# A change to a kernel

A Trainium2 kernel in Tile for eight cores. Each change is traced through the code before it is run; then its result is given, and at the end why.

## The inputs

From the reference program:

~~~python
D_MODEL = 1024
BATCH = 1
SEQ = 256
DEPTH = 2
N_META = 16
HEAD_DIM = 64
N_Q_HEADS = 8
N_KV_HEADS = 2
GROUP = N_Q_HEADS // N_KV_HEADS
ATTN_WIDTH = N_Q_HEADS * HEAD_DIM
KV_WIDTH = N_KV_HEADS * HEAD_DIM
WINDOW = 128
BLOCK = 128
CONV_CH = D_MODEL // 2
CONV_WIDTH = 31
N_BUCKETS = 32
MAX_DISTANCE = 128
D_FF = 2816
N_EXPERTS = 8
TOP_K = 2
D_EXPERT = 1408
N_DENSE = (DEPTH + 1) // 2
N_MOE = DEPTH // 2
ALPHA = (2 * DEPTH) ** 0.25
BETA = (8 * DEPTH) ** -0.25
LN_EPS = 1e-5
Q_END = ATTN_WIDTH
K_END = Q_END + KV_WIDTH
V_END = K_END + KV_WIDTH
GLU_END = V_END + 2 * CONV_CH
GA_END = GLU_END + D_MODEL
GC_END = GA_END + D_MODEL
IN_WIDTH = GC_END
kernel_name = "hybrid_swa_conformer_moe_deepnorm"
_drawn_inputs = setup_float32
def setup_float32(seed: int = 0) -> dict:
    key = jax.random.key(0)
    ks = iter(jax.random.split(key, 32))
    n = lambda shape, s: jax.random.normal(next(ks), shape, jnp.float32) * s
    D = D_MODEL
    return {
        "x": n((BATCH, SEQ, D), 1.0),
        "meta_tokens": n((N_META, D), 1.0),
        "emb_ln_g": 1.0 + n((D,), 0.02),
        "emb_ln_b": n((D,), 0.02),
        "rel_bias": n((N_BUCKETS, N_Q_HEADS), 0.5),
        "w_in": n((DEPTH, D, IN_WIDTH), D ** -0.5),
        "conv_dw": n((DEPTH, CONV_WIDTH, CONV_CH), CONV_WIDTH ** -0.5),
        "conv_b": n((DEPTH, CONV_CH), 0.02),
        "conv_ln_g": 1.0 + n((DEPTH, CONV_CH), 0.02),
        "conv_ln_b": n((DEPTH, CONV_CH), 0.02),
        "sinks": n((DEPTH, N_Q_HEADS), 0.5),
        "w_attn_proj": n((DEPTH, ATTN_WIDTH, D), ATTN_WIDTH ** -0.5),
        "w_conv_proj": n((DEPTH, CONV_CH, D), CONV_CH ** -0.5),
        "w_out": n((DEPTH, D, D), BETA * D ** -0.5),
        "ln1_g": 1.0 + n((DEPTH, D), 0.02),
        "ln1_b": n((DEPTH, D), 0.02),
        "ffn_w_gate": n((N_DENSE, D, D_FF), D ** -0.5),
        "ffn_w_up": n((N_DENSE, D, D_FF), D ** -0.5),
        "ffn_w_down": n((N_DENSE, D_FF, D), BETA * D_FF ** -0.5),
        "router": n((N_MOE, D, N_EXPERTS), D ** -0.5),
        "moe_w_gate": n((N_MOE, N_EXPERTS, D, D_EXPERT), D ** -0.5),
        "moe_w_up": n((N_MOE, N_EXPERTS, D, D_EXPERT), D ** -0.5),
        "moe_w_down": n((N_MOE, N_EXPERTS, D_EXPERT, D), BETA * D_EXPERT ** -0.5),
        "ln2_g": 1.0 + n((DEPTH, D), 0.02),
        "ln2_b": n((DEPTH, D), 0.02),
    }
def setup_float32(seed=0):
    import zlib
    import numpy as np
    out = dict(_drawn_inputs(seed))
    spreads = {}
    factors = {'conv_b': 4.655, 'conv_ln_g': 14.124, 'conv_ln_b': 14.635, 'sinks': 8.0, 'rel_bias': 2.727}
    for name, (base, spread) in spreads.items():
        noise = np.random.default_rng([zlib.crc32(name.encode()), seed]).standard_normal(out[name].shape)
        drawn = base * np.exp(spread * noise) if base else spread * noise
        out[name] = __import__('jax').numpy.asarray(drawn.astype(out[name].dtype))
    for name, factor in factors.items():
        out[name] = (out[name] * factor).astype(out[name].dtype)
    return out
def setup_inputs():
    return {k: jnp.asarray(v).astype(jnp.bfloat16) for k, v in setup_float32(0).items()}
~~~

## The kernel

This version passes the check below.

~~~python
import math
import ml_dtypes
import numpy as np
import concourse.bass as bass
from concourse import mybir
BF = mybir.dt.bfloat16
F32 = mybir.dt.float32
I32 = mybir.dt.int32
AF = mybir.ActivationFunctionType
OP = mybir.AluOpType
AX = mybir.AxisListType
G8 = [list(range(8))]
ALPHA = float((2 * 2) ** 0.25)
EPS = 1e-5
MASK = -30000.0
ORDER = "212101110101120221111010100100010101110001011110000010110001011100000011001000110100100010010111110100100111101000111011000110001000101010011001011011101111"
ALL = ("core_a", "core_b", "hbm")
def input_shard_spec():
    return {
        "rel_bias": (None, ALL),
        "conv_dw": (None, None, ALL),
        "conv_b": (None, ALL),
        "conv_ln_g": (None, ALL),
        "conv_ln_b": (None, ALL),
        "sinks": (None, ALL),
        "w_attn_proj": (None, None, ALL),
        "w_conv_proj": (None, None, ALL),
        "w_out": (None, ALL, None),
        "ffn_w_gate": (None, None, ALL),
        "ffn_w_up": (None, None, ALL),
        "ffn_w_down": (None, ALL, None),
        "moe_w_gate": (None, ALL, None, None),
        "moe_w_up": (None, ALL, None, None),
        "moe_w_down": (None, ALL, None, None),
    }
def _bucket(d):
    n = np.maximum(d, 0)
    nf = np.maximum(n, 1).astype(np.float32)
    large = 16 + (np.log(nf / np.float32(16)) / np.float32(np.log(128 / 16)) * 16).astype(np.int32)
    return np.where(n < 16, n, np.minimum(large, 31))
def _onehot():
    j = np.arange(256)
    jm = np.arange(144)
    dists = [127 - j, 255 - j, 143 - jm, 271 - jm]
    banded = [True, True, False, False]
    cols = []
    for d, banded_ in zip(dists, banded):
        m = np.zeros((33, len(d)), np.float32)
        b = _bucket(d)
        bad = ((d < 0) | (d >= 128)) if banded_ else np.zeros(len(d), bool)
        for i in range(len(d)):
            m[32 if bad[i] else b[i], i] = 1.0
        cols.append(m)
    return np.concatenate(cols, 1)
def kernel(tc, ins, outs):
    nc = tc.nc
    from contextlib import ExitStack
    with ExitStack() as es:
        cp = es.enter_context(tc.tile_pool(name="const", bufs=1))
        wp = es.enter_context(tc.tile_pool(name="wts", bufs=1))
        sp = es.enter_context(tc.tile_pool(name="work", bufs=1))
        gp = es.enter_context(tc.tile_pool(name="gath", bufs=1))
        pp = es.enter_context(tc.tile_pool(name="ps", bufs=4, space=bass.MemoryType.PSUM))
        dp = es.enter_context(tc.tile_pool(name="dram", bufs=1, space=bass.MemoryType.DRAM))
        _Kernel(nc, tc, ins, outs, cp, wp, sp, gp, pp, dp).run()
class _Kernel:
    def __init__(self, nc, tc, ins, outs, cp, wp, sp, gp, pp, dp):
        self.nc, self.tc, self.ins, self.outs = nc, tc, ins, outs
        self.cp, self.wp, self.sp, self.gp, self.pp, self.dp = cp, wp, sp, gp, pp, dp
        self.ncoll = 0
    def mm_ps(self, g):
        return self.pp.tile([128, 512], F32, tag=f"mm{g}", bufs=2, name="mm")
    def st_ps(self, g):
        return self.pp.tile([128, 512], F32, tag=f"st{g}", bufs=1, name="st")
    def tp_ps(self, g, n):
        return self.pp.tile([128, n], BF, tag=f"tp{g}", bufs=1, name="tp")
    def wk(self, g, shape, dt, name, tag=None):
        return self.sp.tile(shape, dt, name=name, tag=(tag or name) + str(g))
    def rsqrt(self, out, x, a, e, p=slice(0, 128)):
        nc = self.nc
        nc.scalar.activation(out, x.bitcast(I32), AF.Exp, scale=self.seed_scale, bias=self.seedb[p])
        nc.vector.tensor_tensor(a, out, out, OP.mult)
        nc.vector.tensor_tensor(e, a, x, OP.mult)
        nc.vector.tensor_scalar(a, e, 0.375, -1.25, OP.mult, OP.add)
        nc.vector.tensor_tensor(a, a, e, OP.mult)
        nc.vector.scalar_tensor_tensor(out, a, 1.875, out, OP.add, OP.mult)
    def sig2(self, out, t, x):
        self.nc.vector.scalar_tensor_tensor(out, t, 1.0, x, OP.add, OP.mult)
    def coll(self, src, dst, inc_kw, feed=0):
        tc = self.tc
        self.ncoll += 1
        with tc.collective(
            replica_groups=G8, shared_outs=[dst], sems=1, stream=f"x{self.ncoll}"
        ) as cc:
            (r,) = cc.sems
            inc = cc.remote_dma_broadcast_einops(dst, src, remote_sem=r, **inc_kw)
            trig = cc.last_trigger
            cc.wait_inc(r, inc, acquire=[dst])
        while self.lazy and feed > 0:
            size, fn = self.lazy.pop(0)
            feed -= size
            d = fn()
            tc.add_manual_dep(
                d.ins, trig.ins.name,
                mybir.DependencyInfo(mybir.DependencyClass.Sync, mybir.DependencyReason.DATA),
                reason="weights behind the exchange",
            )
    def allgather(self, src, dims, dt, name, tag, feed):
        e = self.gp.tile([128, 8] + dims, dt, name=name, tag=tag)
        self.coll(src, e[:].rearrange("p r a b -> p r (a b)") if len(dims) == 2 else e[:],
                  dict(repeat="R p f -> S p R f"), feed)
        return e
    def interleave(self, gens):
        free = {}
        step = 0
        live = [[t, i, gen, None] for i, (t, gen) in enumerate(gens)]
        while live:
            ready = [e for e in live if e[1] == int(ORDER[step])] if step < len(ORDER) else [e for e in live if e[3] is None or e[3] in self.flags]
            e = min(ready, key=lambda e: (max(e[0], self.flags.get(e[3], 0.0)) + 1.5 * (e[1] == 1), e[1]))
            step += 1
            now = max(e[0], self.flags.get(e[3], 0.0))
            e[3] = None
            self.now = now
            try:
                spec = next(e[2])
            except StopIteration:
                live.remove(e)
                continue
            for eng, cost in spec:
                if eng == "W":
                    e[3] = cost
                elif eng == "F":
                    self.flags[cost] = now
                elif eng == "L":
                    now += cost
                else:
                    now = max(now, free.get(eng, 0.0)) + cost
                    free[eng] = now
                    now += 0.15
            e[0] = now
    def load_consts(self):
        nc, ins, cp, sp = self.nc, self.ins, self.cp, self.sp
        bf = ml_dtypes.bfloat16
        eye = np.eye(128, dtype=np.float32)
        i64 = np.concatenate([np.eye(64), np.eye(64)], 0).astype(np.float32)
        packed = np.concatenate([eye[::-1], i64], 1).astype(bf)
        idc = nc.inline_tensor(eye.astype(bf), name="id_const")
        pk = nc.inline_tensor(np.ascontiguousarray(packed), name="pk_const")
        oh = nc.inline_tensor(np.ascontiguousarray(_onehot().astype(bf)), name="oh_const")
        xa = sp.tile([128, 1024], BF, name="xa", tag="gt0")
        xm = sp.tile([16, 1024], BF, name="xm", tag="part0")
        xb = sp.tile([128, 1024], BF, name="xb", tag="gt1")
        self.xs = [xa, xm, xb]
        idt = cp.tile([128, 128], BF, name="idt")
        nc.scalar.preload_act_table_set("exp_and_others")
        rb = cp.tile([33, 1], BF, name="rb")
        nc.vector.memset(rb[:], MASK)
        ohs = sp.tile([33, 800], BF, name="ohs", tag="mact1")
        ve = cp.tile([16, 128], BF, name="ve")
        put = nc.sync.dma_start
        put(out=xa[:], in_=ins["x"][0, 0:128])
        put(out=xm[:], in_=ins["meta_tokens"][:, :])
        put(out=idt[:], in_=idc[:, :])
        put(out=rb[0:32, :], in_=ins["rel_bias"][:, :])
        put(out=ohs[:], in_=oh[:, :])
        put(out=ve[0:8, :], in_=ins["emb_ln_g"].rearrange("(k p) -> k p", p=128))
        put(out=ve[8:16, :], in_=ins["emb_ln_b"].rearrange("(k p) -> k p", p=128))
        put(out=xb[:], in_=ins["x"][0, 128:256])
        self.ident = idt[:]
        self.ve = ve
        small = nc.gpsimd.dma_start
        self.seed_scale = -0.5 * math.log(2.0) / 2**23
        self.seedb = cp.tile([128, 1], F32, name="seedb")
        nc.vector.memset(self.seedb[:], 0.5 * math.log(2.0) * (127 - 0.043))
        self.ones = cp.tile([128, 128], BF, name="ones")
        nc.vector.memset(self.ones[:], 1.0)
        self.avg = cp.tile([128, 128], BF, name="avg")
        nc.vector.memset(self.avg[:], 1.0 / 1024)
        self.cavg = cp.tile([128, 1], BF, name="cavg")
        nc.vector.memset(self.cavg[:], 1.0 / 512)
        self.pk = cp.tile([128, 192], BF, name="pk")
        small(out=self.pk[:], in_=pk[:, :])
        self.rev = self.pk[:, 0:128]
        self.i64 = self.pk[:, 128:192]
        dws = []
        for l in range(2):
            d = cp.tile([16, 128], BF, name=f"dwr{l}")
            nc.vector.memset(d[:], 0.0)
            dws.append(d)
        def dwload(l):
            small(out=dws[l][0:15, :], in_=ins["conv_dw"][l, 0:30].rearrange("(a b) c -> a (b c)", b=2))
            small(out=dws[l][15:16, 0:64], in_=ins["conv_dw"][l, 30:31])
        dwload(0)
        self.vt = cp.tile([96, 128], BF, name="vt")
        nc.vector.memset(self.vt[:], 0.0)
        self.snk = cp.tile([1, 2], BF, name="snk")
        def vecload():
            small(out=self.snk[:], in_=ins["sinks"].rearrange("a b -> b a"))
            row = 64
            for nm in ("conv_b", "conv_ln_g", "conv_ln_b"):
                small(out=self.vt[row:row + 2, 64:128], in_=ins[nm][:, :])
                row += 2
            row = 0
            for nm in ("ln1_g", "ln1_b", "ln2_g", "ln2_b"):
                small(out=self.vt[row:row + 16, :], in_=ins[nm].rearrange("l (k p) -> (l k) p", p=128))
                row += 16
            dwload(1)
        self.vecload = vecload
        self.consts2 = (dws, ohs, rb)
    def bias_consts(self):
        nc, cp, sp = self.nc, self.cp, self.sp
        dws, ohs, rb = self.consts2
        gv = cp.tile([1, 800], BF, name="gv")
        for o, n in ((0, 512), (512, 288)):
            ps = self.st_ps(1)
            nc.tensor.matmul(ps[0:1, 0:n], lhsT=rb[:], rhs=ohs[:, o:o + n], start=True, stop=True)
            nc.scalar.copy(gv[:, o:o + n], ps[0:1, 0:n])
        gd = self.dp.tile([1, 800], BF, name="gd")
        nc.scalar.dma_start(out=gd[:], in_=gv[:])
        self.gd = gd
        self.vecload()
    def hank_load(self):
        gd = self.gd
        self.hank = self.cp.tile([128, 288], BF, name="hank")
        for so, n, st, do in ((0, 128, 256, 0), (512, 16, 144, 256)):
            base = gd[0:1, so:so + n]
            src = bass.AP(tensor=base.tensor, offset=base.offset, ap=[[1, 128], [st, 2], [1, n]])
            self.nc.scalar.dma_start(out=self.hank[:, do:do + 2 * n].rearrange("p (a b) -> p a b", a=2), in_=src)
    def bias_mats(self):
        nc, cp = self.nc, self.cp
        ps = self.st_ps(1)
        nc.tensor.matmul(ps[:, 0:288], lhsT=self.rev, rhs=self.hank[:], start=True, stop=True)
        self.bm = [cp.tile([128, 144], BF, name="bm0"), cp.tile([128, 272], BF, name="bm1")]
        nc.scalar.copy(self.bm[0][:, 0:16], ps[:, 256:272])
        nc.scalar.copy(self.bm[0][:, 16:144], ps[:, 0:128])
        nc.scalar.copy(self.bm[1][:, 0:16], ps[:, 272:288])
        nc.scalar.copy(self.bm[1][:, 16:144], ps[:, 128:256])
        nc.scalar.copy(self.bm[1][:, 144:272], ps[:, 0:128])
    def vec_consts(self):
        nc, cp = self.nc, self.cp
        ps = self.tp_ps(1, 96)
        nc.tensor.transpose(ps[:, 0:96], self.vt[:], self.ident[0:96, 0:96])
        self.vec = cp.tile([128, 96], F32, name="vec")
        nc.vector.tensor_copy(self.vec[:], ps[:, 0:96])
        self.cvh = cp.tile([128, 4], F32, name="cvh")
        nc.vector.tensor_scalar(self.cvh[:], self.vec[:, 66:70], 0.5, None, OP.mult)
        self.avec = cp.tile([128, 64], F32, name="avec")
        nc.vector.tensor_scalar(self.avec[:], self.vec[:, 0:64], ALPHA, None, OP.mult)
    def conv_consts(self, l):
        nc, cp = self.nc, self.cp
        dws, _, _ = self.consts2
        ps = self.tp_ps(1, 16)
        nc.tensor.transpose(ps[:, 0:16], dws[l][:], self.ident[0:16, 0:16])
        col = cp.tile([128, 16], F32, name=f"dwc{l}")
        nc.vector.tensor_scalar(col[:], ps[:, 0:16], 0.5, None, OP.mult)
        dg = cp.tile([128, 16, 64], BF, name=f"diag{l}")
        nc.gpsimd.tensor_tensor(
            dg[:],
            self.i64.unsqueeze(1).broadcast_to([128, 16, 64]),
            col[:].unsqueeze(2).broadcast_to([128, 16, 64]),
            OP.mult,
        )
        self.diag.append(dg)
    def load_weights(self):
        nc, tc, ins, wp = self.nc, self.tc, self.ins, self.wp
        pid = nc.sync.partition_id()
        kv = pid // 4
        self.win, self.wac, self.wo = [], [], []
        dma = nc.sync.dma_start
        self.lazy = []
        def later(size, out, in_):
            self.lazy.append((size, lambda: dma(out=out, in_=in_)))
        chain = []
        def now(size, out, in_):
            d = dma(out=out, in_=in_)
            if len(chain) >= 4:
                tc.add_manual_dep(
                    d.ins, chain[-4].ins.name,
                    mybir.DependencyInfo(mybir.DependencyClass.Sync, mybir.DependencyReason.DATA),
                    reason="short weight queue",
                )
            chain.append(d)
        def win(l, put):
            t = wp.tile([128, 8, 576], BF, name=f"win{l}")
            src = ins["w_in"][l].rearrange("(k p) f -> p k f", p=128)
            o = 0
            for st, n in ((pid * 64 + 768, 64), (pid * 64 + 1280, 64), (kv * 64 + 512, 64), (kv * 64 + 640, 64),
                          (pid * 64, 64), (pid * 128 + 1792, 128), (pid * 128 + 2816, 128)):
                put(n * 2 / 128 * 0.73, t[:, :, o:o + n], src[:, :, bass.ds(st, n)])
                o += n
            self.win.append(t)
        def proj(l, put):
            t = wp.tile([128, 8, 128], BF, name=f"wac{l}")
            put(0.73, t[0:64], ins["w_attn_proj"][l].rearrange("(r d) f -> d r f", d=64))
            put(0.73, t[64:128], ins["w_conv_proj"][l].rearrange("(r d) f -> d r f", d=64))
            self.wac.append(t)
            t = wp.tile([128, 1, 1024], BF, name=f"wo{l}")
            put(0.75, t[:, 0], ins["w_out"][l])
            self.wo.append(t)
        win(0, now)
        proj(0, now)
        self.fg = wp.tile([128, 8, 384], BF, name="fg")
        self.fu = wp.tile([128, 8, 384], BF, name="fu")
        self.fd = wp.tile([128, 3, 1024], BF, name="fd")
        for t, nm in ((self.fg, "ffn_w_gate"), (self.fu, "ffn_w_up")):
            nc.vector.memset(t[:, :, 352:384], 0.0)
            src = ins[nm][0].rearrange("(k p) f -> p k f", p=128)
            for k in (0, 4):
                now(1.09, t[:, k:k + 4, 0:352], src[:, k:k + 4])
        nc.vector.memset(self.fd[96:128, 2, :], 0.0)
        now(1.59, self.fd[:, 0:2, :], ins["ffn_w_down"][0, 0:256].rearrange("(k p) f -> p k f", p=128))
        now(0.6, self.fd[0:96, 2, :], ins["ffn_w_down"][0, 256:352])
        win(1, now)
        proj(1, later)
        self.rt = wp.tile([128, 8, 8], BF, name="rt")
        now(0.1, self.rt[:], ins["router"][0].rearrange("(k p) e -> p k e", p=128))
        self.mg = wp.tile([128, 8, 1408], BF, name="mg")
        self.mu = wp.tile([128, 8, 1408], BF, name="mu")
        self.md = wp.tile([128, 11, 1024], BF, name="md")
        for k in range(8):
            for t, nm in ((self.mg, "moe_w_gate"), (self.mu, "moe_w_up")):
                src = ins[nm][0, 0].rearrange("(k p) f -> p k f", p=128)
                later(1.09, t[:, k:k + 1], src[:, k:k + 1])
        src = ins["moe_w_down"][0, 0].rearrange("(k p) f -> p k f", p=128)
        for k in range(11):
            later(0.8, self.md[:, k:k + 1], src[:, k:k + 1])
    def startup(self):
        nc, gp, cp = self.nc, self.gp, self.cp
        xa, xm, xb = self.xs
        vps = self.tp_ps(1, 96)
        nc.tensor.transpose(vps[:, 0:16], self.ve[:], self.ident[0:16, 0:16])
        vec = self.vece = cp.tile([128, 16], F32, name="vece")
        for g, T in ((0, 144), (1, 128)):
            self.h[g] = gp.tile([128, 8, T], BF, name=f"hin{g}", tag=f"eQ{g}")
        mv = cp.tile([128, 2, 3], F32, name="mv")
        rs = cp.tile([128, 4, 3], F32, name="ers")
        nc.vector.memset(mv[:], 1.0)
        junk = self.wk(1, [128, 1024], BF, "junk", tag="part")
        bs = self.wk(0, [128, 2, 6], F32, "bs")
        def act_stats(x, n, i):
            nc.scalar.activation(junk[0:n], x[0:n], AF.Copy, scale=1.0 / 1024, accum_out=mv[0:n, 0, i:i + 1])
            nc.scalar.activation(junk[0:n], x[0:n], AF.Square, scale=1.0 / 32, accum_out=rs[0:n, 3, i:i + 1])
        def var(n, i):
            nc.vector.tensor_tensor(rs[0:n, 2, i:i + 1], mv[0:n, 0, i:i + 1], mv[0:n, 0, i:i + 1], OP.mult)
            nc.vector.tensor_tensor(mv[0:n, 1, i:i + 1], rs[0:n, 3, i:i + 1], rs[0:n, 2, i:i + 1], OP.subtract)
        def norm(x, n, i):
            nc.vector.tensor_scalar(x[0:n, :], x[0:n, :], mv[0:n, 0, i:i + 1], rs[0:n, 1, i:i + 1], OP.subtract, OP.mult)
        def tp4(x, n, k, ps):
            for j in range(4):
                nc.tensor.transpose(ps[:, j * n:j * n + n], x[0:n, (k + j) * 128:(k + j + 1) * 128], self.ident[0:n, 0:n])
        def evac(g, c0, kk, ps, act):
            o = self.h[g][:, kk, c0:c0 + 128]
            src = ps[:, (kk % 4) * 128:(kk % 4) * 128 + 128]
            if act:
                nc.scalar.activation(o, src, AF.Identity, bias=vec[:, 8 + kk:9 + kk], scale=vec[:, kk:kk + 1])
            else:
                nc.vector.tensor_scalar(o, src, vec[:, kk:kk + 1], vec[:, 8 + kk:9 + kk], OP.mult, OP.add)
        mmt = lambda g: self.pp.tile([128, 512], BF, tag=f"mm{g}", bufs=2, name="mmt")
        act_stats(xm, 16, 1)
        for j in range(2):
            nc.vector.bn_stats(bs[:, j, :], xa[:, j * 512:(j + 1) * 512])
        nc.vector.bn_aggr(mv[:, :, 0], bs[:])
        var(16, 1)
        nc.vector.tensor_scalar(rs[:, 0, 0:2], mv[:, 1, 0:2], EPS, None, OP.add)
        self.rsqrt(rs[:, 1, 0:2], rs[:, 0, 0:2], rs[:, 2, 0:2], rs[:, 3, 0:2])
        act_stats(xb, 128, 2)
        norm(xa, 128, 0)
        norm(xm, 16, 1)
        nc.vector.tensor_copy(vec[:], vps[:, 0:16])
        self.conv_consts(0)
        pa = [self.tp_ps(0, 512), mmt(0)]
        for i in range(2):
            tp4(xa, 128, 4 * i, pa[i])
        pm = mmt(0)
        for k in range(8):
            nc.tensor.transpose(pm[:, k * 16:k * 16 + 16], xm[0:16, k * 128:(k + 1) * 128], self.ident[0:16, 0:16])
        var(128, 2)
        for k in (1, 3, 5, 7):
            evac(0, 16, k, pa[k // 4], True)
        for k in (0, 2, 4, 6):
            evac(0, 16, k, pa[k // 4], False)
        hm = self.wk(0, [128, 8, 16], F32, "hm", tag="z")
        c = lambda i: vec[:, i:i + 8].unsqueeze(2).broadcast_to([128, 8, 16])
        nc.vector.tensor_tensor(hm[:], pm[:, 0:128].rearrange("p (k n) -> p k n", n=16), c(0), OP.mult)
        nc.vector.tensor_tensor(self.h[0][:, :, 0:16], hm[:], c(8), OP.add)
        nc.vector.tensor_scalar(rs[:, 0, 2:3], mv[:, 1, 2:3], EPS, None, OP.add)
        self.rsqrt(rs[:, 1, 2:3], rs[:, 0, 2:3], rs[:, 2, 2:3], rs[:, 3, 2:3])
        norm(xb, 128, 2)
        self.bias_consts()
        def finish_b():
            pb = [self.tp_ps(1, 512), mmt(1)]
            for i in range(2):
                tp4(xb, 128, 4 * i, pb[i])
                yield (("P", 0.5),)
            for k in range(8):
                evac(1, 0, k, pb[k // 4], k % 2 == 1)
                if k % 2:
                    yield (("D", 0.25),)
        self.finish_b = finish_b
    def own_embed(self, g):
        m = 18 if g == 0 else 16
        hs = self.gp.tile([128, 8, m], F32, name=f"hs0{g}", tag=f"hs{g}", bufs=2)
        for d0, w, base in (((2, 16, 16), (0, 2, 0)) if g == 0 else ((0, 16, 0),)):
            self.nc.vector.tensor_scalar(hs[:, :, d0:d0 + w], self.h[g][:, :, bass.ds(self.pidv * w + base, w)], ALPHA,
                                         None, OP.mult)
        self.hs[g] = hs
    def hk(self, l, g, k, real=False):
        h = self.h[g]
        if l == 0:
            return h[:, k, :]
        return h[:, :, k, 2:18] if (real and g == 0) else h[:, :, k, :]
    def own_ln(self, g, ps, scale, hs, n, gi, bi, name, last=False):
        nc, gp = self.nc, self.gp
        z = self.wk(g, [128, 8, n], F32, f"z{n}", tag="z")
        zb = self.wk(g, [128, 2, 8, n], BF, f"zb{n}", tag="zb2")
        nc.vector.scalar_tensor_tensor(z[:], ps.rearrange("p (k n) -> p k n", n=n), scale, hs, OP.mult, OP.add)
        nc.scalar.activation(zb[:, 1], z[:], AF.Square)
        nc.vector.tensor_copy(zb[:, 0], z[:])
        st = self.st_ps(g)
        sv = st[:, 0:2 * n].rearrange("p (a n) -> p a n", a=2)
        for k in range(8):
            nc.tensor.matmul(sv, lhsT=self.avg[:], rhs=zb[:, :, k, :], start=k == 0, stop=k == 7)
        yield (("D", 0.2), ("A", 0.2), ("P", 0.2))
        q = self.wk(g, [128, 6, n], F32, f"lq{n}", tag="lq")
        m, m2, x, r, a, e = (q[:, i] for i in range(6))
        b = lambda v: v.unsqueeze(1).broadcast_to([128, 8, n])
        c = lambda v, i: v[:, i:i + 8].unsqueeze(2).broadcast_to([128, 8, n])
        nc.vector.tensor_copy(m, sv[:, 0])
        nc.vector.tensor_tensor(m2, m, m, OP.mult)
        nc.vector.scalar_tensor_tensor(x, sv[:, 1], EPS, m2, OP.add, OP.subtract)
        nc.vector.tensor_tensor(z[:], z[:], b(m), OP.subtract)
        nc.scalar.activation(r, x.bitcast(I32), AF.Exp, scale=self.seed_scale, bias=self.seedb[:])
        nc.vector.tensor_tensor(a, r, r, OP.mult)
        nc.vector.tensor_tensor(e, a, x, OP.mult)
        nc.vector.tensor_scalar(a, e, 0.375, -1.25, OP.mult, OP.add)
        nc.vector.tensor_tensor(a, a, e, OP.mult)
        nc.vector.tensor_tensor(z[:], z[:], c(self.vec, gi), OP.mult)
        nc.vector.scalar_tensor_tensor(r, a, 1.875, r, OP.add, OP.mult)
        nc.vector.tensor_tensor(z[:], z[:], b(r), OP.mult)
        hb = self.wk(g, [128, 8, n], BF, f"hb{n}", tag="hb")
        nc.vector.tensor_tensor(hb[:], z[:], c(self.vec, bi), OP.add)
        yield (("D", 0.6), ("A", 0.2), ("D", 1.5))
        self.ln_out = hb, z, (name, n, bi)
    def keep_h(self, g):
        _, z, (name, n, bi) = self.ln_res[g]
        hn = self.gp.tile([128, 8, n], F32, name=name, tag=f"hs{g}", bufs=2)
        self.nc.vector.scalar_tensor_tensor(
            hn[:], z[:], ALPHA, self.avec[:, bi:bi + 8].unsqueeze(2).broadcast_to([128, 8, n]), OP.mult, OP.add
        )
        self.hs[g] = hn
    def mixer(self, l, g):
        nc, sp, gp = self.nc, self.sp, self.gp
        S = self.S[l]
        W = self.win[l]
        T = 144 if g == 0 else 128
        t0 = 0 if g == 0 else 144
        off = 16 if (l == 1 and g == 0) else 0
        Tq = T - off
        mixed = l == 1 and g == 0
        inter = l == 0 and g == 0
        rj = lambda ap, j: ap.rearrange("p (r j) -> p r j", j=j)
        def nat(dst, d0, src):
            if not mixed:
                return [(dst[:, d0:d0 + T], src)]
            s = rj(src, 18)
            return [(rj(dst[:, d0 + 16:d0 + 144], 16), s[:, :, 2:18]), (rj(dst[:, d0:d0 + 16], 2), s[:, :, 0:2])]
        def proj(ps, c0, n, real=False):
            t = ps if l == 0 else rj(ps, 18 if (mixed and not real) else 16)
            for k in range(8):
                nc.tensor.matmul(t, lhsT=W[:, k, c0:c0 + n], rhs=self.hk(l, g, k, real), start=k == 0, stop=k == 7)
        pv, pk = self.mm_ps(g), self.mm_ps(g)
        proj(pv[:, 0:T], 0, 128)
        yield (("P", 1.0),)
        proj(pk[:, 0:T], 128, 128)
        th = self.wk(g, [64, 144], F32, "th")
        nc.scalar.activation(th[:, 0:T], pv[64:128, 0:T], AF.Tanh, scale=0.5)
        X, kv, V = S["X"], S["kv"], S["V"]
        for (d, s), (_, t) in zip(nat(X[0:64], 30 + t0, pv[0:64, 0:T]), nat(X[0:64], 30 + t0, th[:, 0:T])):
            self.sig2(d, t, s)
        nc.scalar.copy(X[64:128, 29 + t0:29 + t0 + T], X[0:64, 30 + t0:30 + t0 + T])
        yield (("P", 1.0), ("F", f"x{l}{g}"), ("W", f"x{l}0"))
        for d, s in nat(kv, t0, pk[:, 0:T]):
            nc.vector.tensor_copy(d, s)
        hi = slice(64, 128)
        c0 = t0 + off
        ps = self.mm_ps(g)
        for i in range(15):
            nc.tensor.matmul(ps[64:128, 0:Tq], lhsT=self.diag[l][:, i, :], rhs=X[:, 2 * i + c0:2 * i + c0 + Tq],
                             start=i == 0, stop=False)
        nc.tensor.matmul(ps[64:128, 0:Tq], lhsT=self.diag[l][0:64, 15, :], rhs=X[0:64, 30 + c0:30 + c0 + Tq],
                         start=False, stop=True)
        yield (("P", 1.9),)
        zc = self.wk(g, [128, 144], F32, "zc")
        cb = self.vec[hi, 64 + l:65 + l]
        zb = self.wk(g, [128, 2, 144], BF, "zb")
        nc.vector.tensor_scalar(zb[hi, 0, 0:Tq], ps[hi, 0:Tq], cb, None, OP.add)
        nc.scalar.activation(zb[hi, 1, 0:Tq], ps[hi, 0:Tq], AF.Square, bias=cb)
        nc.vector.tensor_scalar(zc[hi, 0:Tq], ps[hi, 0:Tq], cb, None, OP.add)
        pq = self.mm_ps(g)
        proj(pq[0:64, 0:Tq], 256, 64, True)
        yield (("P", 1.0),)
        ns = 2 if inter else 1
        st = self.st_ps(g)
        for a in range(2):
            nc.tensor.matmul(st[:, a * ns:a * ns + 1], lhsT=zb[hi, a, Tq - 128:Tq], rhs=self.cavg[hi, :], start=True, stop=True)
            if inter:
                nc.tensor.matmul(st[0:16, 2 * a + 1:2 * a + 2], lhsT=zb[hi, a, 0:16], rhs=self.cavg[hi, :], start=True, stop=True)
        tp = self.tp_ps(g, 128)
        vsrc = kv[hi, t0:t0 + T]
        if g == 0:
            nc.tensor.transpose(tp[0:16, 0:64], vsrc[:, 0:16], self.ident[hi, 64:128])
            nc.tensor.transpose(tp[:, 64:128], vsrc[:, 16:144], self.ident[hi, 64:128])
        else:
            nc.tensor.transpose(tp[:, 0:64], vsrc, self.ident[hi, 64:128])
        qT = self.wk(g, [64, 144], BF, "qT")
        nc.scalar.activation(qT[:, 0:Tq], pq[0:64, 0:Tq], AF.Copy, scale=0.125)
        if g == 0:
            nc.scalar.copy(V[0:16, 0, :], tp[0:16, 0:64])
            nc.scalar.copy(V[:, 1, :], tp[:, 64:128])
        else:
            nc.scalar.copy(V[:, 2, :], tp[:, 0:64])
        if inter:
            sb = self.cst0
            nc.vector.tensor_copy(sb[:, 0:4:2], st[:, 0:4:2])
            nc.vector.tensor_copy(sb[0:16, 1:4:2], st[0:16, 1:4:2])
        else:
            sb = self.wk(g, [128, 2], F32, "cst")
            nc.vector.tensor_copy(sb[:], st[:, 0:2])
        sg = self.allgather(sb[:], [2 * ns], F32, f"sg{l}{g}", f"csg{g}", 1.5)
        self.flags[f"sg{l}{g}"] = self.now + 3.0
        yield (("P", 0.3), ("A", 0.3), ("F", f"kv{l}{g}"), ("W", f"kv{l}0" if l or g else "bias"))
        send = self.wk(g, [128, 144], BF, "send")
        nk = 144 if g == 0 else 272
        real_dst, meta_dst = send[:, 0:128], None
        if inter:
            s3 = rj(send[:, :], 18)
            real_dst, meta_dst = s3[:, :, 2:18], s3[:, :, 0:2]
        tiles = [(16 - off if g == 0 else 0, 128, nk)]
        if inter:
            tiles.append((0, 16, 16))
        tail = [None]
        for q0, nq, nkk in tiles:
            sc = self.mm_ps(g)
            nc.tensor.matmul(sc[0:nq, 0:nkk], lhsT=qT[:, q0:q0 + nq], rhs=kv[0:64, 0:nkk], start=True, stop=False)
            bm = self.bm[g][:, 0:nkk] if nq == 128 else self.bm[0][:, 16:32]
            nc.tensor.matmul(sc[0:nq, 0:nkk], lhsT=self.ident[:, 0:nq], rhs=bm, start=False, stop=True)
            nc.tensor.matmul(sc[0:nq, nkk:nkk + 1], lhsT=self.ones[0:1, 0:nq], rhs=self.snk[:, l:l + 1], start=True, stop=True)
            yield (("P", 0.4),)
            nm = self.wk(g, [128, 1], F32, "nm")
            nc.vector.tensor_reduce(nm[0:nq], sc[0:nq, 0:nkk + 1], AX.X, OP.max, negate=True)
            P = self.wk(g, [128, 273], BF, "P")
            sm = self.wk(g, [128, 1], F32, "sm")
            nc.scalar.activation(P[0:nq, 0:nkk + 1], sc[0:nq, 0:nkk + 1], AF.Exp, bias=nm[0:nq], accum_out=sm[0:nq])
            yield (("D", 0.3), ("A", 0.4))
            nc.vector.reciprocal(sm[0:nq], sm[0:nq])
            nc.vector.tensor_scalar(P[0:nq, 0:nkk], P[0:nq, 0:nkk], sm[0:nq], None, OP.mult)
            chunks = [(0, 0, 16)]
            if nkk > 16:
                chunks.append((1, 16, 128))
            if nkk > 144:
                chunks.append((2, 144, 128))
            tp = self.tp_ps(g, 384)
            PT = self.wk(g, [128, 3, 128], BF, "PT")
            for c, o, n in chunks:
                nc.tensor.transpose(tp[0:n, c * 128:c * 128 + nq], P[0:nq, o:o + n], self.ident[0:nq, 0:nq])
            yield (("D", 0.4), ("P", 0.3))
            nc.vector.tensor_copy(PT[0:16, 0, 0:nq], tp[0:16, 0:nq])
            if len(chunks) > 1:
                nc.scalar.copy(PT[:, 1:len(chunks), :], tp[:, 128:128 * len(chunks)].rearrange("p (a b) -> p a b", b=128))
            po = self.st_ps(g)
            for i, (c, o, n) in enumerate(chunks):
                nc.tensor.matmul(po[0:64, 0:nq], lhsT=V[0:n, c, :], rhs=PT[0:n, c, 0:nq], start=i == 0,
                                 stop=i == len(chunks) - 1)
            yield (("A", 0.3), ("P", 0.3))
            if nq == 128:
                nc.scalar.copy(real_dst[0:64], rj(po[0:64, 0:128], 16) if inter else po[0:64, 0:128])
            else:
                nc.scalar.copy(meta_dst[0:64], rj(po[0:64, 0:16], 2))
        pg = self.mm_ps(g)
        for j in range(2):
            proj(pg[:, j * Tq:(j + 1) * Tq], 320 + 128 * j, 128, True)
        tg = self.wk(g, [128, 2, 144], F32, "tg")
        if inter:
            for j in range(2):
                t3, p1 = rj(tg[:, j, :], 18), pg[:, j * 144:(j + 1) * 144]
                nc.scalar.activation(t3[:, :, 2:18], rj(p1[:, 16:144], 16), AF.Tanh, scale=0.5)
                nc.scalar.activation(t3[:, :, 0:2], rj(p1[:, 0:16], 2), AF.Tanh, scale=0.5)
        else:
            nc.scalar.activation(tg[:, :, 0:Tq], pg[:, 0:2 * Tq].rearrange("p (a b) -> p a b", a=2), AF.Tanh, scale=0.5)
        if l == 0:
            self.own_embed(g)
        else:
            self.keep_h(g)
        yield (("A", 0.2), ("W", f"sg{l}{g}"))
        q = self.wk(g, [128, 7, ns], F32, f"cq{ns}", tag="cq")
        nc.vector.tensor_reduce(q[:, 0:2].rearrange("p a b -> p (a b)"), sg[:].rearrange("p r f -> p f r"), AX.X, OP.add)
        nc.vector.tensor_tensor(q[:, 2], q[:, 0], q[:, 0], OP.mult)
        nc.vector.scalar_tensor_tensor(q[:, 3], q[:, 1], EPS, q[:, 2], OP.add, OP.subtract)
        self.rsqrt(q[:, 4], q[:, 3], q[:, 5], q[:, 6])
        yield (("D", 0.5), ("A", 0.2), ("D", 0.8))
        st = self.st_ps(g)
        for a, row in ((0, 0), (1, 4)):
            o = a * Tq
            nc.tensor.matmul(st[hi, o + Tq - 128:o + Tq], lhsT=q[:, row, 0:1].broadcast_to([128, 64]), rhs=self.identf[:],
                             start=True, stop=True)
            if inter:
                nc.tensor.matmul(st[hi, o:o + 16], lhsT=q[0:16, row, 1:2].broadcast_to([16, 64]),
                                 rhs=self.identf[0:16, 0:16], start=True, stop=True)
        yield (("P", 0.6),)
        m2 = self.wk(g, [128, 144], F32, "cm2")
        v = (hi, slice(0, Tq))
        nc.vector.tensor_tensor(zc[v], zc[v], st[hi, 0:Tq], OP.subtract)
        nc.vector.tensor_tensor(zc[v], zc[v], st[hi, Tq:2 * Tq], OP.mult)
        nc.scalar.activation(m2[v], zc[v], AF.Tanh, scale=self.cvh[hi, l:l + 1], bias=self.cvh[hi, 2 + l:3 + l])
        nc.vector.tensor_scalar(zc[v], zc[v], self.cvh[hi, l:l + 1], self.cvh[hi, 2 + l:3 + l], OP.mult, OP.add)
        yield (("D", 0.6), ("A", 0.4))
        if inter:
            for d, lo, n, j in ((real_dst, 16, 128, 16), (meta_dst, 0, 16, 2)):
                self.sig2(d[hi], rj(m2[hi, lo:lo + n], j), rj(zc[hi, lo:lo + n], j))
        else:
            self.sig2(send[v], m2[v], zc[v])
        e = self.allgather(send[:, 0:Tq], [Tq], BF, f"e2{l}{g}", f"eP{g}", 1.5)
        yield (("D", 0.3), ("L", 2.2))
        ya, yc = self.mm_ps(g), self.mm_ps(g)
        for r in range(8):
            nc.tensor.matmul(ya[:, 0:Tq], lhsT=self.wac[l][0:64, r, :], rhs=e[0:64, r, :], start=r == 0, stop=r == 7)
            nc.tensor.matmul(yc[:, 0:Tq], lhsT=self.wac[l][64:128, r, :], rhs=e[64:128, r, :], start=r == 0, stop=r == 7)
        yield (("P", 1.2),)
        m1 = self.wk(g, [128, 144], F32, "m1")
        m3 = self.wk(g, [128, 144], F32, "m3")
        mix = self.wk(g, [128, 1, 144], BF, "mix")
        self.sig2(m1[:, 0:Tq], tg[:, 0, 0:Tq], ya[:, 0:Tq])
        self.sig2(m3[:, 0:Tq], tg[:, 1, 0:Tq], yc[:, 0:Tq])
        nc.vector.tensor_tensor(mix[:, 0, 0:Tq], m1[:, 0:Tq], m3[:, 0:Tq], OP.add)
        yield (("D", 0.8),)
        yield from self.down(l, g, mix[:, :, 0:Tq], self.wo[l], 1, Tq, f"e3{l}{g}")
        n = Tq // 8
        hs = self.hs[g]
        o = hs.shape[2] - n
        yield from self.own_ln(g, self.down_ps[g], 0.5, hs[:, :, o:o + n], n, 8 * l, 16 + 8 * l, f"h1{l}{g}")
        self.ln_res[g] = self.ln_out
        hb = self.ln_out[0]
        self.h[g] = self.allgather(hb[:].rearrange("p k n -> p (k n)"), [8, n], BF, f"e4{l}{g}", f"eR{g}", 1.5)
        if l == 1:
            if g == 0:
                self.rtf = self.cp.tile([128, 8, 8], F32, name="rtf")
                nc.scalar.copy(self.rtf[:], self.rt[:])
            self.route(g, self.ln_out[1])
        self.keep_h(g)
        yield (("L", 2.2),)
    def down(self, l, g, act, wd, nb, T, name):
        nc, gp = self.nc, self.gp
        n8 = T // 8
        part = self.wk(g, [128, 8, 8, n8], BF, f"part{T}", tag="part")
        pv = part[:].rearrange("p s k n -> p k s n")
        per = 512 // T
        for i, j0 in enumerate(range(0, 8, per)):
            n = min(per, 8 - j0)
            ps = self.mm_ps(g)
            for j in range(n):
                for b in range(nb):
                    nc.tensor.matmul(ps[:, j * T:(j + 1) * T], lhsT=wd[:, b, (j0 + j) * 128:(j0 + j + 1) * 128],
                                     rhs=act[:, b, :], start=b == 0, stop=b == nb - 1)
            src = ps[:, 0:n * T].rearrange("p (a s b) -> p a s b", s=8, b=n8)
            if i % 2:
                nc.vector.tensor_copy(pv[:, j0:j0 + n], src)
            else:
                nc.scalar.copy(pv[:, j0:j0 + n], src)
            yield (("P", 0.07 * n * nb), ("A", 0.0))
        e = gp.tile([128, 8, T], BF, name=name, tag=f"eP{g}")
        self.coll(part[:].rearrange("p s k n -> p s (k n)"), e[:], dict(rearrange="R p S f -> S p R f"), 1.5)
        yield (("D", 0.6), ("L", 2.2))
        ps = self.mm_ps(g)
        for r in range(8):
            nc.tensor.matmul(ps[:, 0:T], lhsT=self.ident, rhs=e[:, r, :], start=r == 0, stop=r == 7)
        self.down_ps[g] = ps[:, 0:T]
        yield (("P", 0.7),)
    def after(self, l, g, n):
        yield from self.own_ln(g, self.down_ps[g], 1.0, self.hs[g][:], n, 32 + 8 * l, 48 + 8 * l, f"h2{l}{g}", l == 1)
        self.ln_res[g] = self.ln_out
        hb = self.ln_out[0]
        if l == 0:
            self.h[g] = self.allgather(hb[:].rearrange("p k n -> p (k n)"), [8, n], BF, f"e6{l}{g}", f"eQ{g}", 1.5)
            yield (("L", 2.2),)
        else:
            yield from self.store(g, hb)
    def ffn(self, g):
        nc = self.nc
        T = 144 if g == 0 else 128
        act = self.wk(g, [128, 3, T], BF, f"fact{T}", tag="fact")
        pg, pu = self.mm_ps(g), self.mm_ps(g)
        t = self.wk(g, [128, 3 * T], F32, f"ft{T}", tag="ft")
        for ps, w in ((pg, self.fg), (pu, self.fu)):
            for b in range(3):
                o = ps[:, b * T:(b + 1) * T].rearrange("p (r j) -> p r j", r=8)
                for k in range(8):
                    nc.tensor.matmul(o, lhsT=w[:, k, b * 128:(b + 1) * 128], rhs=self.h[g][:, :, k, :], start=k == 0,
                                     stop=k == 7)
            yield (("P", 2.0),)
            if ps is pg:
                nc.scalar.activation(t[:], pg[:, 0:3 * T], AF.Tanh, scale=0.5)
                self.sig2(t[:], t[:], pg[:, 0:3 * T])
        nc.vector.scalar_tensor_tensor(act[:].rearrange("p a b -> p (a b)"), t[:], 0.5, pu[:, 0:3 * T], OP.mult, OP.mult)
        yield (("D", 0.5),)
        yield from self.down(0, g, act, self.fd, 3, T, f"e50{g}")
        yield from self.after(0, g, T // 8)
    def route(self, g, z):
        nc, gp = self.nc, self.gp
        h = self.wk(g, [128, 8, 16], F32, "hf")
        nc.vector.tensor_tensor(h[:], z[:], self.vec[:, 24:32].unsqueeze(2).broadcast_to([128, 8, 16]), OP.add)
        ps = self.st_ps(g)
        for k in range(8):
            nc.tensor.matmul(ps[0:16, 0:8], lhsT=h[:, k, :], rhs=self.rtf[:, k, :], start=k == 0, stop=k == 7)
        q = self.wk(g, [16, 40], F32, "rq")
        lg, top, ex, cw, s = q[:, 0:8], q[:, 8:16], q[:, 16:24], q[:, 24:32], q[:, 32:40]
        nc.vector.tensor_copy(lg, ps[0:16, 0:8])
        nc.vector.max(top, lg)
        nc.vector.tensor_scalar(s[:, 0:1], top[:, 0:1], -1.0, None, OP.mult)
        nc.scalar.activation(ex, lg, AF.Exp, bias=s[:, 0:1])
        nc.scalar.activation(s[:, 1:2], top[:, 1:2], AF.Exp, bias=s[:, 0:1])
        nc.vector.tensor_scalar(s[:, 1:2], s[:, 1:2], 1.0, None, OP.add)
        nc.vector.reciprocal(s[:, 2:3], s[:, 1:2])
        nc.vector.scalar_tensor_tensor(cw, lg, top[:, 1:2], ex, OP.is_ge, OP.mult)
        nc.vector.tensor_scalar(cw, cw, s[:, 2:3], 0.5, OP.mult, OP.mult)
        cg = gp.tile([128, 8], F32, name=f"cg{g}")
        self.coll(cw, cg[:], dict(repeat="R p f -> S (R p) f"))
        self.cw[g] = cg
    def moe(self, g):
        nc = self.nc
        act = self.wk(g, [128, 11, 128], BF, "mact")
        crep = self.wk(g, [128, 128], F32, "crep")
        T = 128
        h = self.h[g]
        for b0 in range(0, 11, 4):
            n = min(4, 11 - b0)
            pg, pu = self.mm_ps(g), self.mm_ps(g)
            for ps, w in ((pg, self.mg), (pu, self.mu)):
                for b in range(n):
                    o = ps[:, b * T:(b + 1) * T].rearrange("p (r j) -> p r j", r=8)
                    for k in range(8):
                        nc.tensor.matmul(o, lhsT=w[:, k, (b0 + b) * 128:(b0 + b + 1) * 128],
                                         rhs=h[:, :, k, :], start=k == 0, stop=k == 7)
                yield (("P", n * 0.45),)
                if b0 == 0 and ps is pg:
                    mine = self.wk(g, [128, 1], F32, "mine")
                    nc.vector.tensor_copy(mine[:], self.cw[g][:, bass.ds(self.pidv, 1)])
                    st = self.st_ps(g)
                    nc.tensor.matmul(st[:, 0:128], lhsT=mine[:].broadcast_to([128, 128]), rhs=self.identf[:], start=True,
                                     stop=True)
                    nc.vector.tensor_copy(crep[:], st[:, 0:128])
                if ps is pg:
                    t = self.wk(g, [128, 512], F32, "gt")
                    nc.scalar.activation(t[:, 0:n * T], pg[:, 0:n * T], AF.Tanh, scale=0.5)
                    self.sig2(t[:, 0:n * T], t[:, 0:n * T], pg[:, 0:n * T])
                    t3 = t[:, 0:n * T].rearrange("p (a b) -> p a b", b=T)
                    nc.vector.tensor_tensor(t3, t3, crep[:].unsqueeze(1).broadcast_to([128, n, T]), OP.mult)
            u3 = pu[:, 0:n * T].rearrange("p (a b) -> p a b", b=T)
            nc.vector.tensor_tensor(act[:, b0:b0 + n, :], t3, u3, OP.mult)
        yield (("D", 0.6),)
        yield from self.down(1, g, act, self.md, 11, 128, f"e51{g}")
        yield from self.after(1, g, 16)
    def store(self, g, hb):
        nc, gp = self.nc, self.gp
        ps = self.tp_ps(g, 1024)
        for k in range(8):
            nc.tensor.transpose(ps[0:16, k * 128:(k + 1) * 128], hb[:, k, :], self.ident)
        o = self.wk(g, [16, 1024], BF, "o", tag="part")
        nc.vector.tensor_copy(o[:, 0:512], ps[0:16, 0:512])
        nc.scalar.copy(o[:, 512:1024], ps[0:16, 512:1024])
        e = gp.tile([128, 1024], BF, name=f"e6o{g}", tag=f"eQ{g}")
        self.coll(o[:], e[:], dict(repeat="R p f -> S (R p) f"))
        nc.sync.dma_start(out=self.outs[0][0, g * 128:(g + 1) * 128, :], in_=e[:])
        yield (("L", 2.0),)
    def group(self, g):
        if g == 1:
            yield from self.finish_b()
        yield from self.mixer(0, g)
        yield from self.ffn(g)
        yield from self.mixer(1, g)
        if g == 0:
            while self.lazy:
                self.lazy.pop(0)[1]()
        yield from self.moe(g)
    def consts(self):
        nc, cp = self.nc, self.cp
        self.vec_consts()
        self.hank_load()
        yield (("P", 0.1), ("D", 0.3))
        yield (("L", 3.5),)
        self.bias_mats()
        yield (("P", 0.3), ("A", 0.7), ("F", "bias"))
        yield (("L", 4.0),)
        self.conv_consts(1)
        yield (("D", 0.1),)
    def run(self):
        nc, tc, cp, gp = self.nc, self.tc, self.cp, self.gp
        E = mybir.EngineType
        self.flags = {}
        self.now = 0.0
        self.diag = []
        self.h, self.hs, self.cw, self.ln_res, self.down_ps = ([None, None] for _ in range(5))
        with tc.manual_schedule(engines={E.PE, E.Activation, E.DVE}):
            self.load_consts()
            self.load_weights()
            self.pidv = nc.vector.partition_id()
            self.cst0 = cp.tile([128, 4], F32, name="cst0")
            nc.vector.memset(self.cst0[:], 0.0)
            self.S = []
            for l in range(2):
                self.S.append({
                    "X": gp.tile([128, 304], BF, name=f"X{l}"),
                    "kv": gp.tile([128, 272], BF, name=f"kv{l}"),
                    "V": gp.tile([128, 3, 64], BF, name=f"V{l}"),
                })
                nc.vector.memset(self.S[l]["X"][:, 0:30], 0.0)
            self.identf = cp.tile([128, 128], F32, name="identf")
            nc.gpsimd.tensor_copy(self.identf[:], self.ident)
            self.startup()
            self.interleave([(11.0, self.group(0)), (11.8, self.group(1)), (12.5, self.consts())])
~~~

## The check

Each version is built for the chip and then run in the instruction-level simulator with its race detector on. The run must end, and the outputs must be finite and agree with the reference within bounds. A version can fail by a data race, a semaphore race, a deadlock, NaN or inf, wrong values, a read of memory that it has not written, or a refusal by the build. The simulator fills memory that was never written with NaN and refuses most reads of bytes that still belong to an earlier tile. Tile gives a tile its slot at its first write; tiles of one tag take their slots in the order in which the code first writes them, while other ready work may be reordered; a deadlock over slots is found when the kernel is built. The race detector takes semaphore waits and drains, with what follows from them, as order. Queue order serves between TensorE's matmuls and transposes, except in the row-tile case below; on another engine it does not order a compute instruction's write after an earlier compute instruction's read, whatever the distance. It also counts as data races, when nothing orders them, two engines on one PSUM bank and 32-partition quadrant, reads included; two matmuls from different row tiles of one tiling mode into one bank and quadrant; and two Pool instructions in which different Q7 cores both read or both write the same 16 partitions, the cores being counted from each operand's start partition. A wait on an engine's compute instruction covers its earlier compute instructions. Most reads of SBUF or PSUM bytes last written under another tensor's name are refused, padding included.

## Change 1, to the kernel above

~~~diff
--- before.py
+++ after.py
@@ -13,7 +13,7 @@
 ALPHA = float((2 * 2) ** 0.25)
 EPS = 1e-5
 MASK = -30000.0
-ORDER = "212101110101120221111010100100010101110001011110000010110001011100000011001000110100100010010111110100100111101000111011000110001000101010011001011011101111"
+ORDER = "121210010111012202122110110101000100100100101001010011000011110010100001110100110101100000000001010100111110100001110101101011010001010010101011101011001111111"
 ALL = ("core_a", "core_b", "hbm")
 def input_shard_spec():
     return {
@@ -784,8 +784,10 @@
     def consts(self):
         nc, cp = self.nc, self.cp
         self.vec_consts()
+        yield (("P", 0.1), ("D", 0.3))
+        yield (("L", 1.5),)
         self.hank_load()
-        yield (("P", 0.1), ("D", 0.3))
+        yield (("A", 0.1),)
         yield (("L", 3.5),)
         self.bias_mats()
         yield (("P", 0.3), ("A", 0.7), ("F", "bias"))
~~~

### Trace

1. Hunks in order.
   - `ORDER` is replaced. It fixes which generator `interleave` advances at each step: 0 and 1 are the groups, 2 is `consts()`. It therefore sets the code order of every PE, Activation and DVE instruction, and so the first-write order in tags `st1` and `tp1`, which `consts()` shares with group 1.
   - In `consts()`, two yields now stand between `vec_consts()` and `hank_load()`, and the yield after `hank_load()` becomes `(("A", 0.1),)`. No shape, tag or semaphore changes in this hunk.

2. Does the count of 2s fit the longer generator? The yields are now: after `vec_consts`, L 1.5, after `hank_load`, L 3.5, after `bias_mats`, L 4.0, after `conv_consts(1)`. That makes seven. The new string begins `1212100101110122021221`, with 2 at positions 1, 3, 14, 15, 17, 19 and 20, also seven. The final StopIteration falls to the branch used past the end of the string. The count fits.

3. What runs at each 2?
   - Position 1: `vec_consts`.
   - Position 3: only the L 1.5 yield.
   - Position 14: `hank_load`.
   - Position 15: only the L 3.5 yield.
   - Position 17: `bias_mats`.
   - Position 19: only the L 4.0 yield.
   - Position 20: `conv_consts(1)`.

   `self.gd` is made in `bias_consts()`, called in `startup` before interleaving, so `hank_load` finds it. `self.hank` is written at 14 and read at 17. These close.

4. Is `self.vec` present before the convolution reads it? Group 1 is advanced at 0, 2, 4, 7, 9, 10, 11, 13 and 18. Its first six steps are `finish_b`, the seventh and eighth are the `pv` and `pk` projections, and the ninth, at 18, is the convolution. Group 0 is advanced at 5, 6, 8, 12 and 16. Its second step, at 6, writes `X`, and its third, at 8, is the convolution. The `cb` read follows after that, past position 1. `X` of group 0 also precedes group 1's convolution at 18. Closed.

5. Do the late `consts` steps meet a live group 1 PSUM tile? At 17, `bias_mats` takes `st1`. Group 1 has done eight steps and has not called `st_ps` yet. At 20, `conv_consts(1)` takes `tp1`. Group 1 has finished its convolution, which uses only `mm1`, and the `finish_b` tile was evacuated by its step 6. Both close.

6. Does the early step meet one? The old string starts with 2: `vec_consts` wrote and read its `tp1` tile before group 1 began. The new string starts `12`. Position 0 enters `finish_b`: `pb = [self.tp_ps(1, 512), mmt(1)]`, then `tp4(xb, 128, 0, pb[0])`, then a yield. So `pb[0]` holds the only slot of `tp1` (`bufs=1`), and none of its readers has been issued.

   Position 1 runs `ps = self.tp_ps(1, 96)` and `nc.tensor.transpose(ps[:, 0:96], self.vt[:], ...)`. This is the first write of a second `tp1` tile. It must wait until every accessor of `pb[0]` is done.

7. Who are those accessors? Apart from the transposes of `tp4` already issued at position 0, they are `evac(1, 0, k, pb[k // 4], k % 2 == 1)` for k = 0 to 3. The pair k = 0, 1 runs at position 4, and k = 2, 3 at position 7. k = 0 and 2 go to DVE through `nc.vector.tensor_scalar`; k = 1 and 3 go to Activation.

8. Can DVE reach k = 0 before the blocked transpose? Position 1 also issues `nc.vector.tensor_copy(self.vec[:], ps[:, 0:96])`, which needs that transpose. DVE is among the `manual_schedule` engines, so the copy stands ahead of the evacuation at position 4. The Trainium skill's PSUM page describes the VectorE queue as strict FIFO, so the hardware cannot pass it either. The ring is:
   - the vec transpose waits for the release of `pb[0]`;
   - the release waits for DVE's k = 0 evacuation;
   - that evacuation sits behind the vec copy;
   - the vec copy waits for the vec transpose.

   PE is also stuck ahead of position 2's transposes.

9. Could another slot or reordering open the ring? `tp_ps` passes `bufs=1`, and both calls pass g = 1. Reordering would help only if DVE were free to move the evacuation forward. The body of `manual_schedule` is not printed, but fixed order on the named engines is the purpose of `ORDER`. The different widths, 512 and 96, do not matter, since one tag shares one slot sized to its largest tile.

10. Weighing. The generator count, the consts data and the later PSUM uses hold. The `tp1` ring at positions 0 to 4 arises from the first two characters of `ORDER` and does not depend on timing. The forecast is a slot deadlock found when the kernel is built, before any value is computed. The remaining doubt is how strictly the manual order binds DVE.

Verdict before the run: it deadlocks (chance of passing: 14 in 100).

### Result

The version deadlocked.

~~~text
concourse.bass_interp.DeadlockException: Deadlock detected!
Tile e300_735 (needed by I-737, InstRemoteDMABroadcastHostgenTriggerAnt from kernel.py::92) is waiting for a slot of tag 'eP0' of pool 'gath' (bufs=1); all of that tag's slots are held by e200_642.
Tile e301_781 (needed by I-783, InstRemoteDMABroadcastHostgenTriggerAnt from kernel.py::92) is waiting for a slot of tag 'eP1' of pool 'gath' (bufs=1); all of that tag's slots are held by e201_651.
Tile tp_305 (needed by I-306, InstMatmult from kernel.py::242) is waiting for a slot of tag 'tp1' of pool 'ps' (bufs=1); all of that tag's slots are held by tp_299.
If the tiles on a line above must be live at the same time, raise bufs= for their tag or give some of them another tag.
Core 0, ins I-308, InstTensorCopy from kernel.py::244 deadlocked waiting for instruction I-306, InstMatmult from kernel.py::242 to complete in instruction I-308
Core 0, ins I-310, InstTensorScalarPtr from kernel.py::246 deadlocked waiting for instruction I-308, InstTensorCopy from kernel.py::244 to complete in instruction I-310
Core 0, ins I-312, InstTensorScalarPtr from kernel.py::248 deadlocked waiting for instruction I-308, InstTensorCopy from kernel.py::244 to complete in instruction I-312
Core 0, ins I-312, InstTensorScalarPtr from kernel.py::248 deadlocked waiting for instruction I-310, InstTensorScalarPtr from kernel.py::246 to start in instruction I-312
Core 0, ins I-313, InstMatmult from kernel.py::350 deadlocked waiting for instruction I-306, InstMatmult from kernel.py::242 to start in instruction I-313
Core 0, ins I-314, InstMatmult from kernel.py::350 deadlocked waiting for instruction I-313, InstMatmult from kernel.py::350 to start in instruction I-314
Core 0, ins I-315, InstMatmult from kernel.py::350 deadlocked waiting for instruction I-314, InstMatmult from kernel.py::350 to start in instruction I-315
Core 0, ins I-316, InstMatmult from kernel.py::350 deadlocked waiting for instruction I-315, InstMatmult 
~~~

## Trying a fix

Steps 6 and 8 found it: tp_305 is the vec tile, whose transpose I-306 waits for tp_299, `pb[0]`; its evacuation I-310 waits behind copy I-308. The opening `12` of `ORDER` must become `21`, which keeps the split of `consts()`. The e300 and e301 lines likely follow from this stall.

~~~diff
--- before.py
+++ after.py
@@ -14,5 +14,5 @@
 EPS = 1e-5
 MASK = -30000.0
-ORDER = "121210010111012202122110110101000100100100101001010011000011110010100001110100110101100000000001010100111110100001110101101011010001010010101011101011001111111"
+ORDER = "211210010111012202122110110101000100100100101001010011000011110010100001110100110101100000000001010100111110100001110101101011010001010010101011101011001111111"
 ALL = ("core_a", "core_b", "hbm")
 def input_shard_spec():
~~~

`vec_consts` now writes and evacuates its `tp1` tile before `finish_b` writes `pb[0]`, as in the passing version. Everything from position 2 on is unchanged, and each generator keeps its step count. `bias_mats` and `conv_consts(1)` still precede group 1's first `st1` and later `tp1` tiles. In layer 1, group 0 has finished its `X`, `kv` and `V` writes before group 1 enters. A race hidden by the early deadlock is the remaining risk, and it looks small. Chance of passing: 91 in 100.

The patched version passed the check.

The run confirms that the ring is gone and that no second fault showed in the check; the patched version was not run on a chip. The patch cures the fault and gives up only group 1's head start of one step over `vec_consts`; the split of `consts()` and the rest of the new order stay. In the cause, "its evacuation I-310" is false: I-310, at line 246 against 244 for the vec copy, is the `self.cvh` scaling.

## Why change 1 failed

The deciding rule comes from the `bufs=1` in `tp_ps`: a tag with one slot gives it to a second tile only after the first tile's last access. On an engine whose order is kept, those accesses must therefore be issued ahead of anything that waits, directly or through other instructions, for the second tile.

Before the change the leading `2` of `ORDER` protected this: `vec_consts` wrote and read its tile before group 1 began.

On a chip. The build stops while the instructions are being ordered, so no program exists and nothing reaches a chip.

The trace in hindsight. The forecast was right. Steps 6 to 8 decided it and hold, and the printed part of the message shows links of the same ring: the wait for the slot and the DVE copy that waits for the transpose. The PE matmuls are held behind that transpose but are no link of the ring. The evacuations of `pb[0]` behind that copy do not appear before the message is cut; that link comes from the code.

Step 1 is false in "every PE, Activation and DVE instruction": `load_consts` and `startup` issue theirs before `interleave` runs.

Step 9 rested on the unprinted body of `manual_schedule`. The result settles that doubt, since the message has instructions waiting for an earlier one on their engine "to start". The patched version passed with the first two characters of `ORDER` exchanged and the later positions kept, which bears out step 10: the fault lay in those two characters.

To carry over. When a hand-written issue order is replaced, replay its first steps against each `bufs=1` tag that two generators share, and check that, on each engine kept in that order, the first tile's accesses come before anything that waits, directly or through other instructions, for the second tile.
